# A change to a kernel

A Trainium2 kernel in raw Bass. Each change is traced through the code before it is run; then its result is given, and at the end why.

## The inputs

From the reference program:

~~~python
D_MODEL = 2048
BATCH = 1
SEQ = 512
DEPTH = 1
DEC_BATCH = 8
DEC_SEQ = 4
PAST_LEN = 4096
PAGE_SIZE = 128
HEAD_DIM = 128
N_META = 16
H_ATT = D_MODEL // 256
H_CONV = D_MODEL // 512
H_MLSTM = D_MODEL // 512
D_ATT = H_ATT * HEAD_DIM
D_CONV = H_CONV * HEAD_DIM
D_MLSTM = H_MLSTM * HEAD_DIM
D_MIX = D_ATT + D_CONV + D_MLSTM
CONV_WIDTH = 3
D_FF = 4 * D_MODEL
Q_BLOCK = 128
CHUNK = 128
D_IN = 3 * D_ATT + 3 * D_CONV + 4 * D_MLSTM + 2 * H_MLSTM
ALPHA = (2 * DEPTH) ** 0.25
BETA_INIT = (8 * DEPTH) ** -0.25
SB_SCALE = HEAD_DIM ** -0.5
SB_BIAS_INIT = -6.0
MLSTM_K_SCALE = HEAD_DIM ** -0.5
LN_EPS = 1e-5
RMS_EPS = 1e-6
kernel_name = 'hymba_sb_conv_mlstm_step'
_drawn_inputs = setup_inputs
def setup_inputs(seed: int = 0) -> dict:
    key = jax.random.key(seed)
    ks = jax.random.split(key, 23)
    f32 = jnp.float32
    n_pages = PAST_LEN // PAGE_SIZE
    n_phys = (DEC_BATCH * n_pages * 5) // 4
    def nrm(k, shape, scale=1.0):
        return jax.random.normal(k, shape, f32) * scale
    page_table = jax.random.permutation(ks[4], n_phys)[: DEC_BATCH * n_pages]
    page_table = page_table.reshape(DEC_BATCH, n_pages).astype(jnp.int32)
    return {
        'x_prompt': nrm(ks[0], (BATCH, SEQ, D_MODEL)),
        'x_sample': nrm(ks[1], (DEC_BATCH, DEC_SEQ, D_MODEL)),
        'cache_k': nrm(ks[2], (DEPTH, n_phys, PAGE_SIZE, H_ATT, HEAD_DIM)),
        'cache_v': nrm(ks[3], (DEPTH, n_phys, PAGE_SIZE, H_ATT, HEAD_DIM)),
        'page_table': page_table,
        'state_conv': nrm(ks[5], (DEPTH, DEC_BATCH, CONV_WIDTH - 1, D_CONV)),
        'state_C': nrm(ks[6], (DEPTH, DEC_BATCH, H_MLSTM, HEAD_DIM, HEAD_DIM), 0.1),
        'state_n': nrm(ks[7], (DEPTH, DEC_BATCH, H_MLSTM, HEAD_DIM), 0.1),
        'state_m': nrm(ks[8], (DEPTH, DEC_BATCH, H_MLSTM)),
        'meta_tokens': nrm(ks[9], (N_META, D_MODEL)),
        'w_in': nrm(ks[10], (DEPTH, D_MODEL, D_IN), D_MODEL ** -0.5),
        'sb_bias': SB_BIAS_INIT + nrm(ks[22], (DEPTH, H_ATT), 0.1),
        'conv_w': nrm(ks[11], (DEPTH, CONV_WIDTH, D_CONV), CONV_WIDTH ** -0.5),
        'b_i': nrm(ks[12], (DEPTH, H_MLSTM), 0.1),
        'b_f': 3.0 + nrm(ks[13], (DEPTH, H_MLSTM), 0.5),
        'g_mix': 1.0 + nrm(ks[14], (DEPTH, D_MIX), 0.05),
        'w_out': nrm(ks[15], (DEPTH, D_MIX, D_MODEL), BETA_INIT * D_MIX ** -0.5),
        'ln1_g': 1.0 + nrm(ks[16], (DEPTH, D_MODEL), 0.05),
        'ln1_b': nrm(ks[17], (DEPTH, D_MODEL), 0.02),
        'w_up': nrm(ks[18], (DEPTH, D_MODEL, D_FF), D_MODEL ** -0.5),
        'w_down': nrm(ks[19], (DEPTH, D_FF, D_MODEL), BETA_INIT * D_FF ** -0.5),
        'ln2_g': 1.0 + nrm(ks[20], (DEPTH, D_MODEL), 0.05),
        'ln2_b': nrm(ks[21], (DEPTH, D_MODEL), 0.02),
    }
def setup_inputs(seed=0):
    import zlib
    import numpy as np
    out = dict(_drawn_inputs(seed))
    spreads = {}
    factors = {'ln1_b': 2.687, 'ln2_b': 2.772}
    for name, (base, spread) in spreads.items():
        noise = np.random.default_rng([zlib.crc32(name.encode()), seed]).standard_normal(out[name].shape)
        drawn = base * np.exp(spread * noise) if base else spread * noise
        out[name] = __import__('jax').numpy.asarray(drawn.astype(out[name].dtype))
    for name, factor in factors.items():
        out[name] = (out[name] * factor).astype(out[name].dtype)
    return out
~~~

## The kernel

This version passes the check below. Parts that the changes do not touch are left out, as marked.

~~~python
import math
from contextlib import ExitStack
import concourse.bass as bass
from concourse import mybir
F32 = mybir.dt.float32
F32R = mybir.dt.float32r
I32 = mybir.dt.int32
ALU = mybir.AluOpType
ACT = mybir.ActivationFunctionType
P = 128
D = 2048
KT = D // P
KH = KT // 2
NMETA, SEQ = 16, 512
TP = NMETA + SEQ
NB, NQ = 8, 4
NS = NB * NQ
T = TP + NS
HALF = T // 2
NTT = 5
TAIL = T - 4 * P
TM = T - NMETA
HALF_M = TM // 2
TT = [(t * P, P if t < 4 else TAIL) for t in range(NTT)]
TTM = [(t * P, P if t < 4 else NS) for t in range(NTT)]
HA, HC, HM = 8, 4, 4
HD = 128
NPAGE, PAGE = 32, 128
# ... lines 29 to 35 left out
U_MQ, U_MK, U_MV, U_MO = (3 * HA + 3 * HC + i * HM for i in range(4))
U_GATE = U_MO + HM
COL_GATE = U_GATE * HD
class Chain:
    def __init__(self, eng, sem, base=0):
        self.eng, self.sem, self.base, self.n = eng, sem, base, 0
    def __call__(self, ins):
        self.n += 1
        ins.then_inc(self.sem, 1)
        self.eng.wait_ge(self.sem, self.base + self.n)
# ... lines 46 to 49 left out
def two(ap):
    return ap.rearrange("p (a b) -> p a b", a=2)
def page_of(eng, dram, pages, n):
    return bass.ds(eng.value_load(pages[0:1, bass.ds(n, 1)], min_val=0, max_val=dram["cache_k"].shape[1] - 1), 1)
# ... lines 54 to 58 left out
    return bass.AP(column.tensor, column.offset, [column.ap[0], [0, n]])
NSTEP = 8
NR = PAGE // 32
NJ = HA // 2
ROW = HA * HD
# ... lines 64 to 86 stand in the diff
def value_slot(m):
    return m % VR if m < LAST else (VR, VR + 1, 1, 2, 0)[(m - LAST) % (VR + EXTRA)]
def value_before(m):
    return next((n for n in range(m - 1, -1, -1) if value_slot(n) == value_slot(m)), None)
def value_fill(m):
    return 1 + sum(value_slot(n) == value_slot(m) for n in range(m))
def value_issue(m):
    n = value_before(m)
    return TAIL_SLOT - 2 if m in (LAST, LAST + 1) else (-1 if n is None else n // 2) + LAG
def without_meta(u):
    return u < U_K or U_BC <= u < U_CC or U_MQ <= u < U_MK or U_MO <= u < U_GATE
def half_columns(u, half):
# ... lines 99 to 106 stand in the diff
    keep["prj_sems"] = []
    RAW, WH, STAGE = 3, 3, 3
    XT = 4 * NTT
    with ExitStack() as ctx:
        def sb(name, shape, dt=F32):
            return ctx.enter_context(nc.sbuf_tensor("prj_" + name, shape, dt))
        def sem(name):
            keep["prj_sems"].append(nc.alloc_semaphore("prj_" + name))
            return keep["prj_sems"][-1]
        def ps(name, shape):
            return ctx.enter_context(nc.psum_tensor("prj_" + name, shape, F32))
        xh, xl = sb("xh", [P, KT, T], F32R), sb("xl", [P, KT, T], F32R)
        raw = [sb(f"raw{i}", [P, CK, 2 * P]) for i in range(RAW)]
        wh = [sb(f"wh{i}", [P, CK, 2 * P], F32R) for i in range(WH)]
        wl = [sb(f"wl{i}", [P, CK, 2 * P], F32R) for i in range(WH)]
        stage = [sb(f"stage{i}", [P, T]) for i in range(STAGE)]
# ... lines 123 to 127 left out
        fade, drop, enter = ig, lf, x1[:, 0:NS]
        small = spare[0:HM, 7 * T:7 * T + 96]
        cols = keep["cols"]
        b_col, e_col = (cols[:, i * NTT * HM:(i + 1) * NTT * HM].rearrange("p (t m) -> p t m", t=NTT) for i in range(2))
# ... lines 132 to 139 left out
        aT = base[:, 2 * NR * ROW:2 * NR * ROW + 1024].rearrange("p (s j w c) -> p s j w c", s=NSTEP, j=NJ, w=4)
# ... lines 141 to 143 left out
        page_of_row, lane, key_rows = (sb(x, [P, NB * NSTEP], I32) for x in ("page_of_row", "lane", "key_rows"))
        x_nat = [k_nat[t // 2][:, 2 * (t % 2):2 * (t % 2) + 2, :] for t in range(4)] + [v_nat[:, 0:2, :]]
        x_nat = [x.rearrange("p a n -> p (a n)") for x in x_nat]
        G = ps("G", [P, 4, 512])
        S = ps("S", [P, 2, 512])
        O, X = ps("O", [P, 512]), ps("X", [P, 512])
        BANKS = [G[:, i, :] for i in range(4)] + [S[:, 0, :], S[:, 1, :], O[:, :], X[:, :]]
        x_in = [sem(f"x_in{i}") for i in range(NTT)]
        raw_full = [sem(f"raw_full{i}") for i in range(RAW)]
        stored = [sem(f"stored{i}") for i in range(STAGE)]
        k_in = [sem(f"k_in{i}") for i in range(2)]
        v_in = [sem(f"v_in{i}") for i in range(VR)]
        (x_ps, xh_done, xl_done, scratch_out, hi_done, lo_done, unit0_done, chunk_done, evac_done, consts, small_in, pages_in,
         table_in, kt_done, q_done, qk_done, p_done, dve, a_done, aT_ps, aT_done, av_done, o_copied, oT_ps,
         o_taken, gate_in, gate_dve, gate_act, gate_ps, gate_out, att_in) = (sem(x) for x in (
             "x_ps xh_done xl_done scratch_out hi_done lo_done unit0_done chunk_done evac_done consts small_in pages_in "
             "table_in kt_done q_done qk_done p_done dve a_done aT_ps aT_done av_done o_copied oT_ps "
             "o_taken gate_in gate_dve gate_act gate_ps gate_out att_in").split())
        v_in += [sem(f"v_last{i}") for i in range(EXTRA)]
# ... lines 163 to 174 stand in the diff
                eng.wait_ge(lo_done, n - RAW + 1)
            if gate_chunk(n):
                k0 = 8 * (n - QCHUNK)
                src = w_in[:, k0:k0 + 8, COL_GATE + 8 - P:COL_GATE + 8]
# ... lines 179 to 185 stand in the diff
        def _(sp):
            meta, xp = dram["meta_tokens"], dram["x_prompt"][0]
            xs = dram["x_sample"].rearrange("b q d -> (b q) d")
            load_w(sp, 0)
            for t, (t0, r) in enumerate(TT):
                if t == 0:
                    sp.dma_start(x_nat[0][0:NMETA, :], meta).then_inc(x_in[0], 16)
                    sp.dma_start(x_nat[0][NMETA:P, :], xp[0:P - NMETA, :]).then_inc(x_in[0], 16)
                elif t < 4:
                    sp.dma_start(x_nat[t], xp[t0 - NMETA:t0 - NMETA + P, :]).then_inc(x_in[t], 16)
                else:
                    sp.dma_start(x_nat[4][0:NMETA, :], xp[SEQ - NMETA:SEQ, :]).then_inc(x_in[4], 16)
                    sp.dma_start(x_nat[4][NMETA:TAIL, :], xs).then_inc(x_in[4], 16)
            def load_v(m):
                if value_before(m) is not None:
                    sp.wait_ge(av_done, value_before(m) + 1)
                elif m >= LAST:
                    sp.wait_ge(kt_done, NB * NSTEP - 1)
                step, half = divmod(m, 2)
                b, s = divmod(step, NSTEP)
                for q in range(2):
                    src = dram["cache_v"][0][page_of(sp, dram, pages, b * NPAGE + 8 * (2 * half + q) + s)].rearrange("a t h d -> (a t) (h d)")
                    sp.dma_start(value(m, q), src).then_inc(v_in[value_slot(m)], 16)
            def load_gates():
                sp.wait_ge(qk_done, NB * NSTEP)
                is_stored(sp, U_GATE)
                gates = dram["prj_scratch"][U_GATE]
# ... lines 213 to 218 left out
            def load_heads():
                sp.wait_ge(kt_done, NB * NSTEP)
                sp.dma_start(bias8, every_partition(dram["sb_bias"], HA)).then_inc(att_in, 16)
                for h in range(2):
                    for j, u in enumerate((U_Q, U_K, U_V)):
                        is_stored(sp, u + h)
                        sp.dma_start(keep["heads"][h][j], dram["prj_scratch"][u + h]).then_inc(att_in, 16)
            for n in range(1, RAW):
                load_w(sp, n)
            sp.dma_start(pages[:, :], dram["page_table"].rearrange("(a b) n -> a (b n)", a=1)).then_inc(pages_in, 16)
# ... lines 229 to 235 stand in the diff
                if k == -QCHUNK:
                    sp.wait_ge(pages_in, 16)
# ... lines 238 to 245 stand in the diff
                    if value_issue(m) == k:
                        load_v(m)
                if k == TAIL_SLOT + 2:
                    load_heads()
# ... lines 250 to 253 left out
                sp.dma_start(dram["m_sample"][0].rearrange("b m -> m b"), small[:, 80:80 + NB]).then_inc(gate_out, 16)
            sp.wait_ge(gate_act, 3)
            sp.dma_start(dram["gate_scratch"][:, T:T + NS], enter).then_inc(gate_out, 16)
            sp.wait_ge(gate_out, 64)
# ... lines 258 to 264 stand in the diff
            G_.memset(ident[:, :], 0.0).then_inc(consts, 1)
            po.wait_ge(consts, 1)
            G_.affine_select(out=ident[:, :], in_=ident[:, :], compare_op=ALU.not_equal, fill=1.0, base=0,
                             pattern=[[-1, P]], channel_multiplier=1).then_inc(consts, 1)
# ... lines 269 to 274 left out
            for quarter in range(4):
                ins = G_.iota(lane[32 * quarter:32 * (quarter + 1), :], pattern=[[0, NB * NSTEP]], base=0, channel_multiplier=1)
# ... lines 277 to 283 left out
            with nc.allow_non_contiguous_dma("128 words"):
                bias = dram["sb_bias"]
                for j in range(NJ):
                    for w in range(4):
                        for g in range(2):
                            row = 32 * j + 8 * w + NQ * g
# ... lines 290 to 292 left out
            for n in range(NB * NSTEP):
                if n < 2:
                    po.wait_ge(chunk_done, 4 + 5 * n)
# ... lines 296 to 300 left out
            po.wait_ge(kt_done, NB * NSTEP)
# ... lines 302 to 312 left out
            G_.memset(mask_tail[0:NMETA, 512:TP], 1.0).then_inc(consts, 1)
# ... lines 314 to 316 left out
            G_.affine_select(out=mask_tail[:, 0:512], in_=mask_tail[:, 0:512], compare_op=ALU.is_ge, fill=0.0,
                             base=NMETA - 1, pattern=[[0, 512]], channel_multiplier=-1)
# ... lines 319 to 321 left out
        def _(pe):
            mm, tr = nc.tensor.matmul, nc.tensor.transpose
            pe.wait_ge(consts, 2)
            for t, (t0, r) in enumerate(TT):
                pe.wait_ge(x_in[t], 32 if t in (0, 4) else 16)
                for g in range(4):
# ... lines 328 to 330 left out
                        pe.wait_ge(xl_done, n - 7)
                    for k in range(4):
                        last = tr(BANKS[n % 8][:, k * r:(k + 1) * r], x_nat[t][0:r, (4 * g + k) * P:(4 * g + k + 1) * P],
                                  ident[0:r, 0:r])
# ... lines 335 to 365 stand in the diff
            def scores(k):
                b, s = divmod(k, NSTEP)
                pe.wait_ge(kt_done, k + 1)
                if s == 0:
# ... lines 370 to 378 left out
            def weigh(k):
                b, s = divmod(k, NSTEP)
# ... lines 381 to 383 left out
                for half in range(2):
                    m = 2 * k + half
                    pe.wait_ge(v_in[value_slot(m)], 32 * value_fill(m))
                    for q in range(2):
                        quarter = 2 * half + q
                        for j in range(NJ):
                            last = mm(O[32 * j:32 * j + 2 * NQ, 0:2 * HD], aT[:, s, j, quarter, :],
                                      value(m, q)[:, 2 * HD * j:2 * HD * (j + 1)],
                                      start=(s == 0 and quarter == 0), stop=(s == NSTEP - 1 and quarter == 3))
                    last.then_inc(av_done, 1)
            def turn(b, half):
                pe.wait_ge(a_done, b + 1)
                if b + half > 0:
                    pe.wait_ge(aT_done, 2 * b + half)
                if b > 1 and half == 0:
                    pe.wait_ge(o_taken, b - 1)
                for s in range(4):
                    last = tr(X[:, s * P:(s + 1) * P], prob[:, (4 * half + s) * P:(4 * half + s + 1) * P], ident[:, :])
                last.then_inc(aT_ps, 1)
# ... lines 403 to 408 left out
            def turn_gates():
                pe.wait_ge(p_done, 2 * NB)
                pe.wait_ge(gate_dve, 2)
                pe.wait_ge(gate_act, 3)
                for n, row in enumerate((gap, drop)):
                    for t, (t0, r) in enumerate(TT):
                        tr(S[0:r, 0, 64 * n + HM * t:64 * n + HM * (t + 1)], row[:, t0:t0 + r], ident[0:HM, 0:HM])
# ... lines 416 to 431 stand in the diff
                    turn_gates()
            turn_output(NB - 1)
        @block.scalar
        def _(ac):
            A = nc.scalar.activation
            def high(n):
                ac.wait_ge(raw_full[n % RAW], 16 * (n // RAW + 1))
                if n >= WH:
                    ac.wait_ge(chunk_done, n - WH + 1)
# ... lines 441 to 443 left out
            for x in stage:
                A(x[:, 0:NMETA], ident[:, 0:NMETA], ACT.Copy, scale=0.0)
            for n in range(XT):
                t, g = divmod(n, 4)
                t0, r = TT[t]
# ... lines 449 to 476 stand in the diff
                    ac.wait_ge(evac_done, HA)
                else:
                    ac.wait_ge(qk_done, NSTEP * b)
                for quarter in range(4):
                    for db in range(4):
                        out = qd[32 * quarter:32 * (quarter + 1), :, 0, db, 8 * quarter:8 * quarter + NQ]
                        row, j = out.ap[0], out.ap[1]
                        out = bass.AP(out.tensor, out.offset, [row, j, [4 * 32 + NQ, 2], [1, NQ]])
                        ins = A(out, qs[32 * db:32 * (db + 1), :, NQ * b:NQ * (b + 1)].rearrange("p (j g) q -> p j g q", g=2), ACT.Copy)
                ins.then_inc(q_done, 1)
            def probabilities(b, half):
                ac.wait_ge(qk_done, NSTEP * b + 4 * half + 4)
                if b == 0 and half == 0:
                    ac.wait_ge(small_in, 16 * 8 * NJ)
                if b > 0 and half == 0:
                    ac.wait_ge(aT_ps, 2 * b)
                A(prob[:, 512 * half:512 * (half + 1)].rearrange("p (s i r) -> p s r i", s=4, r=NR),
                  S[:, half, :].rearrange("p (s r i) -> p s r i", s=4, r=NR), ACT.Sigmoid, bias=brow[:, 0:1], scale=SCALE).then_inc(p_done, 1)
            def weights(b, half):
                ac.wait_ge(aT_ps, 2 * b + half + 1)
                if b > 0 and half == 0:
                    ac.wait_ge(av_done, 2 * NSTEP * b)
                A(aT[:, 4 * half:4 * half + 4, :, :, :].rearrange("p s j w c -> p (s j w c)"), X[:, :], ACT.Copy).then_inc(aT_done, 1)
            def output(b):
                ac.wait_ge(av_done, 2 * NSTEP * (b + 1))
                if b > 0:
                    ac.wait_ge(oT_ps, b)
                A(o_sb[:, :], O[:, 0:2 * HD], ACT.Copy).then_inc(o_copied, 1)
            loaded = RAW
            for k in range(-QCHUNK, NSLOT):
                b, s = divmod(k, NSTEP)
                late, turning = divmod(k - LAG, NSTEP)
                if s == 0 and 1 <= b <= NB:
# ... lines 510 to 532 stand in the diff
                if k == TAIL_SLOT + 3:
                    ac.wait_ge(gate_dve, 1)
                    A(lf, cf, ACT.Exp).then_inc(gate_act, 1)
                    ac.wait_ge(gate_act, 1)
                    A(x1, lf, ACT.Ln, bias=1.0).then_inc(gate_act, 1)
                if k == TAIL_SLOT + 4:
                    ac.wait_ge(gate_dve, 2)
                    A(drop, m_run, ACT.Exp, scale=-1.0)
                    A(enter, f[:, 0:NS], ACT.Exp)
                    A(small[:, 64:64 + NB], f[:, NQ - 1:NS:NQ], ACT.Exp).then_inc(gate_act, 1)
            output(NB - 1)
        @block.vector
        def _(dv):
# ... lines 546 to 569 left out
            def kept(b, half):
                dv.wait_ge(p_done, 2 * b + half + 1)
# ... lines 572 to 583 left out
            def take_output(b):
                dv.wait_ge(oT_ps, b + 1)
                for g in range(2):
                    src = X[:, g * HD:(g + 1) * HD].rearrange("p (j c) -> p j c", j=NJ)[:, :, NQ * g:NQ * (g + 1)]
# ... lines 588 to 625 left out
            for k in range(-QCHUNK, NSLOT):
                b, s = divmod(k, NSTEP)
                late, turning = divmod(k - LAG, NSTEP)
# ... lines 629 to 645 left out
def phase_mix(nc, dram, keep, rest):
# ... lines 647 to 649 left out
    with ExitStack() as ctx:
        def sb(name, shape, dt=F32):
            return ctx.enter_context(nc.sbuf_tensor("mix_" + name, shape, dt))
        def sem(name):
            return ctx.enter_context(nc.semaphore("mix_" + name))
        def ps(name, shape):
            return ctx.enter_context(nc.psum_tensor("mix_" + name, shape, F32))
# ... lines 657 to 671 left out
        cols = sb("cols", [P, 2 * NTT * HM + HM + HA])
# ... lines 673 to 690 left out
        first = [sum(wide[0:k]) for k in range(NTT)]
# ... lines 692 to 707 left out
        G = [ps(f"G{i}", [P, 2, 512]) for i in range(2)]
        B4, B5, B6, B7 = (ps(f"B{i}", [P, 512]) for i in range(4, 8))
        S45 = [B4, B5]
        AT = [G[0][:, i, :] for i in range(2)]
# ... lines 712 to 730 left out
        SPREAD = (G[1][:, 0, :], G[1][:, 1, :], B5, B6)
# ... lines 732 to 740 left out
        def _(sp):
# ... lines 742 to 771 left out
            for m in range(HM):
                sp.dma_start(m_row[:, m, :], every_partition(rows[m, 0:T], T)).then_inc(rows_in, 16)
                sp.dma_start(sbc[:, m, :], every_partition(rows[m, T:T + NS], NS)).then_inc(rows_in, 16)
            for u in range(2):
                sp.dma_start(w_raw[:, u, :, :], dram["w_out"][0][:, u * P:(u + 1) * P].rearrange("(k p) n -> p k n", p=P))\
                    .then_inc(w_in, 16)
# ... lines 778 to 783 left out
            sp.wait_ge(w_in, 32)
        @block.tensor
        def _(pe):
# ... lines 787 to 818 left out
            def turn(i):
                h, n = divmod(i, NTT)
                t = ORDER[n]
                r = TT[t][1]
                pe.wait_ge(a_done, i + 1)
                if i >= 2:
                    pe.wait_ge(aT_done, i - 1)
                if n == 0:
                    pe.wait_ge(kv_act, h + 1)
                    mm(B6[:, 320:320 + NS], along_row(tn[0:TAIL, h:h + 1], P), ident[0:TAIL, NMETA:TAIL], start=True, stop=True)
                for k in range(t + 1):
                    kr = TT[k][1]
                    last = tr(AT[i % 2][0:kr, k * r:(k + 1) * r], attn[i % 3][0:r, k * P:k * P + kr], ident[0:r, 0:r])
                last.then_inc(aT_ps, 1)
# ... lines 833 to 872 left out
            def similar(m, k):
                q_T, k_T, v_T, o_T = mls[m % 2]
                k0, kr = TT[k]
# ... lines 876 to 878 left out
                end = T if k == 4 else TP
# ... lines 880 to 885 left out
            def gather(m):
# ... lines 887 to 890 left out
                for t, (t0, r) in enumerate(TT):
                    if t < 4:
                        for k in range(t + 1):
                            k0 = TT[k][0]
                            mm(N[t], ws[k][:, t0 - k0:t0 - k0 + P], v[:, k, :], start=(k == 0), stop=(k == t))
                    else:
                        mm(N[4][0:TAIL, :], ws[4][0:TAIL, :], v[0:TAIL, 4, :], start=True, stop=False)
                        for k in range(4):
                            k0 = TT[k][0]
# ... lines 900 to 971 left out
            for h in range(KT):
                if h >= len(SPREAD):
                    pe.wait_ge(norm_done, h - len(SPREAD) + 1)
                out, row = SPREAD[h % len(SPREAD)][:, 0:HALF_M], root_row(h)
                mm(out, along_row(ident_r[:, row:row + 1], P), rs_hi[:, :], start=True, stop=False)
                mm(out, along_row(ident_r[:, row:row + 1], P), rs_lo[:, :], start=False, stop=True).then_inc(bc_ps, 1)
# ... lines 978 to 980 left out
        def _(ac):
            A = nc.scalar.activation
            step = Chain(ac, act)
            def sigmoid(i):
# ... lines 985 to 999 left out
                else:
                    bank = S45[(t + 1) % 2]
# ... lines 1002 to 1005 left out
            def copy_aT(i):
# ... lines 1007 to 1009 left out
                bank = AT[i % 2]
                ac.wait_ge(aT_ps, i + 1)
                if t == 4:
# ... lines 1013 to 1015 left out
                    A(attnT4[0:r, 4, :], bank[0:r, 4 * r:5 * r], ACT.Copy).then_inc(aT_done, 1)
# ... lines 1017 to 1043 left out
            def square(h):
                if h >= len(sq):
                    ac.wait_ge(sq_ps, 1)
                A(sq[h % len(sq)], hT[:, h, NMETA:T], ACT.Square).then_inc(sq_done, 1)
# ... lines 1048 to 1053 left out
            for m in range(HM):
# ... lines 1055 to 1070 left out
                if m == 2:
                    ac.wait_ge(w_in, 32)
# ... lines 1073 to 1096 left out
                for b in range(NB):
                    col = NMETA + NQ * b + NQ - 1
# ... lines 1099 to 1118 left out
            for c in range(2):
                A(sd[c], G[1][:, c, 0:HALF_M], ACT.Sqrt, scale=1.0 / HD, bias=eps[:, 0:1]).then_inc(sd_done, 1)
# ... lines 1121 to 1125 left out
        def _(dv):
            V = nc.vector
            step = Chain(dv, dve)
            step(V.tensor_copy(cols[:, :], keep["cols"]))
# ... lines 1130 to 1153 left out
            for i in range(ITEMS + 4):
# ... lines 1155 to 1161 left out
                if n == 3 and h < HA:
# ... lines 1163 to 1165 left out
                    V.tensor_tensor(hT[:, h, TP:T], own[:, :], B6[:, 256 + NMETA:256 + TAIL], ALU.add).then_inc(tail_done, 1)
# ... lines 1167 to 1187 left out
            def arguments(m, places):
                for n in places:
                    k = ML_ORDER[n]
                    k0, kr = TT[k]
                    end = T if k == 4 else TP
                    V.tensor_scalar(w[m % 2][k][0:kr, :], m_row[0:kr, m, k0:end], b_col[0:kr, k, m:m + 1], 0.0, ALU.add, ALU.min)\
                        .then_inc(e_arg, 1)
            def weights(m, n):
                k = ML_ORDER[n]
                k0, kr = TT[k]
                wk, out = w[m % 2][k], ws[k]
                dv.wait_ge(e_done, NTT * m + n + 1)
                if k == 4:
                    step(V.tensor_tensor(wk[0:kr, :], wk[0:kr, :], mask_tail_le[:, :], ALU.mult))
                else:
                    step(V.tensor_tensor(wk[:, 0:P], wk[:, 0:P], mask_le[:, :], ALU.mult))
                dv.wait_ge(sml_ps, 4 * m + max(n, 1))
                if k == 0:
                    V.tensor_tensor(out[:, 0:512], wk[:, 0:512], SCORE[0], ALU.mult)
                    ins = V.tensor_tensor(out[:, 512:TP], wk[:, 512:TP], B5[:, 0:NMETA], ALU.mult)
                else:
                    ins = V.tensor_tensor(out[0:kr, :], wk[0:kr, :], SCORE[k][0:kr, :], ALU.mult)
                ins.then_inc(w_done, 1)
# ... lines 1211 to 1288 left out
        def _(po):
# ... lines 1290 to 1314 left out
            for h in range(HA):
                po.wait_ge(kv_act, h + 1)
                for n, name in ((1, "k"), (0, "v")):
                    prompt, sample = dram[name + "_prompt"][0, 0], dram[name + "_sample"][0]
                    src = kvn[h % 2]
                    po.dma_start(prompt[0:512, h, :].rearrange("(t p) d -> p t d", p=P), src[:, n, 0:4, :]).then_inc(kv_out[h % 2], 16)
                    po.dma_start(prompt[512:TP, h, :], src[0:NMETA, n, 4, :]).then_inc(kv_out[h % 2], 16)
                    po.dma_start(sample[:, :, h, :].rearrange("b q d -> (b q) d"), src[NMETA:TAIL, n, 4, :]).then_inc(kv_out[h % 2], 16)
# ... lines 1323 to 1345 left out
NPASS = 2 * KT
# ... lines 1347 to 1352 left out
def phase_out(nc, dram, keep, big):
# ... lines 1354 to 1356 left out
    with ExitStack() as ctx:
# ... lines 1358 to 1370 left out
        def sem(name):
            return ctx.enter_context(nc.semaphore("out_" + name))
# ... lines 1373 to 1381 left out
        G = big["G"]
        R, SQ = G[3], G[2]
        SPREAD = [x[:, i, 0:HALF_M] for x in (R, SQ) for i in range(2)]
# ... lines 1385 to 1395 left out
        def _(sp):
            w_out = dram["w_out"][0].rearrange("(k p) n -> p k n", p=P)
            w_up = dram["w_up"][0].rearrange("(k p) n -> p k n", p=P)
            def load_w(n):
                src, u = (w_out, n % KT) if n < NPASS else (w_up, n - NPASS)
                for i, ks in enumerate(HALF_K):
                    sp.wait_ge(lo_done, 2 * (n - 2) + i + 1)
                    sp.dma_start(raw[n % 2][:, ks, :], src[:, ks, u * P:(u + 1) * P]).then_inc(raw_full[n % 2], 16)
            def load_x(j):
# ... lines 1405 to 1407 left out
                at = NMETA + c * HALF_M
# ... lines 1409 to 1439 left out
        def _(pe):
# ... lines 1441 to 1455 left out
            def spread(h):
                if h >= len(SPREAD):
                    pe.wait_ge(norm_done, h - len(SPREAD) + 1)
                row = along_row(ident_r[:, root_row(h):root_row(h) + 1], P)
                mm(SPREAD[h % len(SPREAD)], row, root_hi[:, :], start=True, stop=False)
                mm(SPREAD[h % len(SPREAD)], row, root_lo[:, :], start=False, stop=True).then_inc(bc_ps, 1)
# ... lines 1462 to 1697 left out
CH = 6
NBLK = DFF // (2 * P)
NUP = NBLK - 2
NCHK = NUP // CH
NPAIR = KT // 2
def phase_ff(nc, dram, keep, big):
    xh, xl, raw, ring_h, ring_l, y, G = (big[x] for x in ("xh", "xl", "raw", "ring_h", "ring_l", "y", "G"))
# ... lines 1705 to 1717 left out
    with ExitStack() as ctx:
        def sem(name):
            return ctx.enter_context(nc.semaphore("ff_" + name))
        u2 = keep["small"][:, 0:FB * TM].rearrange("p (a n) -> p a n", a=FB)
        HI, LO = xh + big["th"], xl + big["tl"]
# ... lines 1723 to 1727 left out
        def over(name, shape, at, dt=F32):
# ... lines 1729 to 1735 left out
        SUMS = ("T1", "T3", "T2", "T4")
        COMBOS = 7
# ... lines 1738 to 1755 left out
        X = [[G[2 * i + d // 2][:, d % 2, :] for d in range(DOWN)] for i in range(2)]
# ... lines 1757 to 1779 left out
        def part(slot, kp):
# ... lines 1781 to 1803 left out
        def weights_in(g, role):
            if g < NUP:
                return raw_full[role], 16 * (g + 2)
            place, times = five_at(g, role)
# ... lines 1808 to 1814 left out
        def block_u(b, k, c):
            at = 4 + 2 * (1 - k) + c
# ... lines 1817 to 1821 left out
        def sum_of(b, name):
            at = SUMS.index(name)
# ... lines 1824 to 1832 left out
        def _(sp):
# ... lines 1834 to 1842 left out
            def load_role(g, role):
# ... lines 1844 to 1847 left out
                k0, cols = 1 + CH * chunk, slice((2 * p + role // 2) * P, (2 * p + role // 2 + 1) * P)
                landed, to = five_full[five_at(g, role)[0]], weights_of(g, role)
                if in_halves(g, role):
                    for i in range(2):
                        sp.dma_start(to[:, :, P * i:P * (i + 1)], w_pairs[:, role % 2, k0 + i:k0 + CH:2, cols]).then_inc(landed, 16)
                else:
                    sp.dma_start(to.rearrange("p a (b n) -> p (a b) n", n=P), w_pairs[:, role % 2, k0:k0 + CH, cols]).then_inc(landed, 16)
# ... lines 1855 to 1861 left out
            def fill_window(chunk, n, j):
                at = 2 * COMBOS * chunk + 2 * n + j
# ... lines 1864 to 1967 left out
            for d in range(DOWN):
                sp.dma_start(ys[:, QUARTERS[d]], out_s[NS * d:NS * (d + 1), :]).then_inc(stored, 16)
            for t in range(NT - 1):
                sp.wait_ge(end_dve, DVE_AT[f"out {t}"])
                sp.dma_start(yp[tokens(t), :], out[t]).then_inc(stored, 16)
            for d in range(DOWN):
                sp.wait_ge(end_dve, DVE_AT[f"out 3.{d}"])
                sp.dma_start(yp[tokens(3), QUARTERS[d]], out[3][:, QUARTERS[d]]).then_inc(stored, 16)
            for q in range(4):
                sp.wait_ge(raw_full[q], 16 * NBLK)
            sp.wait_ge(stored, 16 * (DOWN + NT - 1 + DOWN))
        @block.tensor
        def _(pe):
# ... lines 1981 to 2012 left out
            def seven(g):
                banks, wide = banks_of(g), g < NUP
                v = g - NUP
                for n, (role, x) in enumerate(PRODUCTS):
# ... lines 2017 to 2031 left out
                    if wide:
                        hi, lo, nk = HI[x], LO[x], KH
                    else:
# ... lines 2035 to 2037 left out
                        at = 2 * COMBOS * chunk + 2 * n
                        hi, lo = (window[:, (at + j) % NSLOTS, :, :] for j in range(2))
                        nk = CH
# ... lines 2041 to 2060 left out
            def down_last(base):
# ... lines 2062 to 2064 left out
                for t in range(NT):
                    if t >= 2:
                        pe.wait_ge(end_dve, DVE_AT[f"centre {t - 2}"])
                    for d in range(DOWN):
# ... lines 2069 to 2073 left out
                        bank = X[t % 2][d]
# ... lines 2075 to 2095 left out
        def _(ac):
            A = nc.scalar.activation
            def high(n, src, wide=True):
# ... lines 2099 to 2104 left out
                A(ring(ring_h, n, wide), src, ACT.Copy).then_inc(hi_done, 1)
            def take(m, out):
                A(two(out), G[m][:, :, 0:HALF_M], ACT.Copy).then_inc(copied, 1)
# ... lines 2108 to 2140 left out
            def copy(out, bank, g, n):
                ac.wait_ge(up_done, product_at(g, n))
                A(out, bank, ACT.Copy).then_inc(copied, 1)
# ... lines 2144 to 2165 left out
            for g in range(NUP):
                b, banks = block_of(g), banks_of(g)
# ... lines 2168 to 2217 left out
        def _(dv):
            V = nc.vector
            def low(n, src, wide=True):
                dv.wait_ge(hi_done, n + 1)
                V.tensor_tensor(ring(ring_l, n, wide), src, ring(ring_h, n, wide).bitcast(F32), ALU.subtract).then_inc(lo_done, 1)
            def relu_square(x):
                V.scalar_tensor_tensor(x, x, 0.0, x, ALU.max, ALU.mult).then_inc(relu_done, 1)
            def add_first(t):
                dv.wait_ge(down_ps, t + 1)
                out = two(y[:, first_tile(t), :])
                V.scalar_tensor_tensor(out, G[2 + t % 2][:, :, 0:HALF_M], 1.0 / ALPHA, out, ALU.mult, ALU.add).then_inc(y_done, 1)
# ... lines 2229 to 2316 left out
            for g in range(NUP):
                b, banks = block_of(g), banks_of(g)
# ... lines 2319 to 2340 left out
            def to_y(out, src):
                V.scalar_tensor_tensor(out, src, 1.0 / ALPHA, out, ALU.mult, ALU.add).then_inc(y_done, 1)
# ... lines 2343 to 2347 left out
            for v in range(NVISIT):
                g = NUP + v
                p, banks = v % NPAIR, banks_of(g)
# ... lines 2351 to 2444 left out
            for d, cols in enumerate(QUARTERS):
                if d == 3:
                    root(3)
                V.scalar_tensor_tensor(out[3][:, cols], X[1][d], mv[:, 4:5], gain[:, cols], ALU.subtract, ALU.mult).then_inc(end_dve, 1)
# ... lines 2449 to 2475 left out
def phase_mlp(nc, dram, keep):
    with ExitStack() as ctx:
# ... lines 2478 to 2485 left out
            tiles = [nc.alloc_sbuf_tensor_at(f"big_x{n}{i}", [P, KH, HALF_M], F32R, offset=big["at"] + (at + j) * COMBO)[:, :, :]
                     for i, at in enumerate(COMBO_AT)]
            big["x" + n], big["t" + n] = tiles[0:4], tiles[4:7]
        big["G"] = [ctx.enter_context(nc.psum_tensor(f"big_G{i}", [P, 2, 512], F32)) for i in range(4)]
# ... lines 2490 to 2499 left out
def program(nc, dram):
    with ExitStack() as ctx:
        def sb(name, shape, dt=F32):
            return ctx.enter_context(nc.sbuf_tensor(name, shape, dt))
# ... lines 2504 to 2528 left out
def kernel(**inputs):
# ... lines 2530 to 2533 left out
    arrays, dram = {}, {}
# ... lines 2535 to 2537 left out
        dram[name] = nc.dram_tensor("in_" + name, a.shape, mybir.dt.from_np(a.dtype), kind="ExternalInput").ap()
    for name, shape in _OUTS:
        dram[name] = nc.dram_tensor("out_" + name, shape, F32, kind="ExternalOutput").ap()
    dram["x_scratch"] = nc.dram_tensor("x_scratch", (2, P, KT, T), F32, kind="Internal").ap()
    dram["prj_scratch"] = nc.dram_tensor("prj_scratch", (NUNIT, P, T), F32, kind="Internal").ap()
# ... lines 2543 to 2548 left out
~~~

## The check

Each version is built for the chip and then run in the instruction-level simulator with its race detector on. The run must end, and the outputs must be finite and agree with the reference within bounds. A version can fail by a data race, a semaphore race, a deadlock, NaN or inf, wrong values, a read of memory that it has not written, or a refusal by the build. The simulator fills memory that was never written with NaN and refuses most reads of bytes that still belong to an earlier tile. The race detector takes semaphore waits and drains, with what follows from them, as order. Queue order serves between TensorE's matmuls and transposes, except in the row-tile case below; on another engine it does not order a compute instruction's write after an earlier compute instruction's read, whatever the distance. It also counts as data races, when nothing orders them, two engines on one PSUM bank and 32-partition quadrant, reads included; two matmuls from different row tiles of one tiling mode into one bank and quadrant; and two Pool instructions in which different Q7 cores both read or both write the same 16 partitions, the cores being counted from each operand's start partition. A wait on an engine's compute instruction covers its earlier compute instructions. Most reads of SBUF or PSUM bytes last written under another tensor's name are refused, padding included.

## Change 1, to the kernel above

~~~diff
--- before.py
+++ after.py
@@ -64,23 +64,29 @@
 NUNIT = 53
 GATE_ROW = 120
 CK = 4
-NCHUNK = 4 * (NUNIT // 2) + 2
-QCHUNK = 4 * (HA // 2)
+NQPAIR = HA // 2
+QCHUNK = 4 * NQPAIR
+NWHOLE = 4 * (NUNIT // 2) + 2
+NCHUNK = NWHOLE + QCHUNK
+GATE_AT = HA
+NPLACE = NUNIT + HA
 LAG = NSTEP + 1
 NSLOT = NB * NSTEP + LAG
-LIGHT = 4
+LIGHT = 8
 TAIL_SLOT = NB * NSTEP
 def first_chunk(k):
     if k <= LAG:
         return QCHUNK + k
-    if k <= NB * NSTEP + 1:
-        return QCHUNK + LAG + (NCHUNK - QCHUNK - LAG - LIGHT) * (k - LAG) // (NB * NSTEP + 1 - LAG)
-    return NCHUNK - LIGHT + LIGHT * (k - NB * NSTEP - 1) // (LAG - 1)
+    if k <= TAIL_SLOT + 1:
+        whole = 3 * (NWHOLE - QCHUNK - LAG)
+        work = (whole + 2 * (QCHUNK - LIGHT)) * (k - LAG) // (TAIL_SLOT + 1 - LAG)
+        return QCHUNK + LAG + work // 3 if work <= whole else NWHOLE + (work - whole) // 2
+    return NCHUNK - LIGHT + LIGHT * (k - TAIL_SLOT - 1) // (LAG - 1)
 def chunks_of(k):
     return range(max(0, first_chunk(k)), min(NCHUNK, first_chunk(k + 1)))
 def pair_and_part(n):
     return divmod(n if n < QCHUNK else n - 2, 4)
-SPILL_AT = 7
+SPILL_EVERY = 6
 NLOAD = 2 * NB * NSTEP
 LAST = NLOAD - 2 * NSTEP
 VR, EXTRA = 3, 2
@@ -99,8 +105,23 @@
     if without_meta(u):
         return slice(NMETA + half * HALF_M, NMETA + (half + 1) * HALF_M)
     return slice(half * HALF, (half + 1) * HALF)
-def place(u):
-    return HA if u == U_GATE else u if u < HA else u + 1
+def pair_units(p):
+    return 2 * (p - NUNIT // 2 if p >= NUNIT // 2 else p)
+def pair_halves(p):
+    return (1,) if p < NQPAIR else (0, 1) if p < NUNIT // 2 else (0,)
+def pair_banks(p, j):
+    if p < NQPAIR:
+        return (2 * j + 1 - p % 2,)
+    return (2 * j, 2 * j + 1) if p < NUNIT // 2 else (2 * j + p % 2,)
+def place(p, j):
+    return 2 * p + j + (1 if p >= NQPAIR else 0)
+def pair_of_place(n):
+    return divmod(n if n < GATE_AT else n - 1, 2)
+def places_of(u):
+    if u == U_GATE:
+        return (GATE_AT,)
+    p, j = divmod(u, 2)
+    return (place(p, j), place(p + NUNIT // 2, j)) if u < HA else (place(p, j),)
 def phase_project(nc, dram, keep):
     ident, qs, o_dec = (keep[x] for x in ("ident", "qs", "o_dec"))
     base = keep["base"]
@@ -163,12 +184,14 @@
         block = ctx.enter_context(nc.Block())
         def gate_chunk(n):
             return QCHUNK <= n < QCHUNK + 2
-        def unit_chunks(u):
-            return QCHUNK + 2 if u == U_GATE else 4 * (u // 2) + 4 + (2 if u >= HA else 0)
+        def chunks_until(n):
+            p, j = pair_of_place(n)
+            return QCHUNK + 2 if n == GATE_AT else 4 * p + 4 + (2 if p >= NQPAIR else 0)
         def ending(k):
-            return [u for u in range(NUNIT) if unit_chunks(u) - 1 in chunks_of(k)]
+            return [n for n in range(NPLACE) if chunks_until(n) - 1 in chunks_of(k)]
         def is_stored(eng, u):
-            eng.wait_ge(stored[place(u) % STAGE], 16 * (place(u) // STAGE + 1))
+            for n in places_of(u):
+                eng.wait_ge(stored[n % STAGE], 16 * (n // STAGE + 1))
         w_in = dram["w_in"][0].rearrange("(k p) n -> p k n", p=P)
         def load_w(eng, n):
             if n >= RAW:
@@ -179,7 +202,8 @@
                 out = flat(raw[n % RAW][:, :, :]).rearrange("p (k n) -> p k n", k=8)
             else:
                 p, part = pair_and_part(n)
-                src = w_in[:, CK * part:CK * part + CK, 2 * P * p:2 * P * (p + 1)]
+                col = P * pair_units(p)
+                src = w_in[:, CK * part:CK * part + CK, col:col + 2 * P]
                 out = raw[n % RAW][:, :, :]
             eng.dma_start(out, src).then_inc(raw_full[n % RAW], 16)
         @block.sync
@@ -229,7 +253,7 @@
             def spill_x(n):
                 half, g = divmod(n, 4)
                 sp.wait_ge(xl_done, XT)
-                sp.wait_ge(chunk_done, SPILL_AT + n)
+                sp.wait_ge(chunk_done, first_chunk(LAG + SPILL_EVERY * n))
                 sp.dma_start(dram["x_scratch"][half][:, 4 * g:4 * g + 4, :], (xl if half else xh)[:, 4 * g:4 * g + 4, :].bitcast(F32))\
                     .then_inc(scratch_out, 16)
             for k in range(-QCHUNK, NSLOT):
@@ -238,8 +262,8 @@
                     sp.wait_ge(x_ps, XT)
                     for m in range(VR):
                         load_v(m)
-                if 0 <= k + QCHUNK < 8:
-                    spill_x(k + QCHUNK)
+                if k >= LAG and (k - LAG) % SPILL_EVERY == 0 and (k - LAG) // SPILL_EVERY < 8:
+                    spill_x((k - LAG) // SPILL_EVERY)
                 if k == TAIL_SLOT:
                     load_gates()
                 for m in range(VR, NLOAD):
@@ -258,7 +282,7 @@
             sp.wait_ge(att_in, 112)
             sp.wait_ge(scratch_out, 16 * 8)
             for i in range(STAGE):
-                sp.wait_ge(stored[i], 16 * len(range(i, NUNIT, STAGE)))
+                sp.wait_ge(stored[i], 16 * len(range(i, NPLACE, STAGE)))
         @block.gpsimd
         def _(po):
             G_ = nc.gpsimd
@@ -335,31 +359,41 @@
                     last.then_inc(x_ps, 1)
             pe.wait_ge(xh_done, XT)
             pe.wait_ge(xl_done, XT)
-            def product_of(n, u, j, nk, width, k0, first, end):
+            def product_of(n, u, j, halves, banks, nk, width, k0, first, end):
                 w_hi = flat(wh[n % WH][:, :, :]).rearrange("p (k n) -> p k n", k=nk)
                 w_lo = flat(wl[n % WH][:, :, :]).rearrange("p (k n) -> p k n", k=nk)
                 m = slice(j * P, (j + 1) * P) if width == 2 * P else slice(0, P)
-                for half in range(2):
+                for half, bank in zip(halves, banks):
                     cols = half_columns(u, half)
-                    out = G[:, 2 * j + half, 0:cols.stop - cols.start]
+                    out = G[:, bank, 0:cols.stop - cols.start]
                     for k in range(nk):
                         mm(out, w_hi[:, k, m], xh[:, k0 + k, cols], start=(first and k == 0), stop=False)
                         mm(out, w_hi[:, k, m], xl[:, k0 + k, cols], start=False, stop=False)
                         last = mm(out, w_lo[:, k, m], xh[:, k0 + k, cols], start=False, stop=(end and k == nk - 1))
                 return last
+            def bank_free(p, j):
+                if p == NQPAIR:
+                    pe.wait_ge(evac_done, GATE_AT + 1)
+                elif p >= 2 and (p < NQPAIR or p >= NUNIT // 2 + 2):
+                    pe.wait_ge(evac_done, place(p - 2, j) + 1)
+                elif p == NUNIT // 2 + 1:
+                    pe.wait_ge(evac_done, place(p - 2, j) + 1)
+                elif p > NQPAIR:
+                    pe.wait_ge(evac_done, place(p - 1, j) + 1)
             def chunk(n):
                 pe.wait_ge(lo_done, n + 1)
                 if gate_chunk(n):
                     g = n - QCHUNK
                     if g == 0:
-                        pe.wait_ge(evac_done, HA - 1)
-                    product_of(n, U_GATE, 0, 8, P, 8 * g, g == 0, g == 1).then_inc(chunk_done, 1)
+                        pe.wait_ge(evac_done, place(NQPAIR - 1, 0) + 1)
+                    product_of(n, U_GATE, 0, (0, 1), (0, 1), 8, P, 8 * g, g == 0, g == 1).then_inc(chunk_done, 1)
                 else:
                     p, part = pair_and_part(n)
                     for j in range(2):
-                        if part == 0 and p > 0:
-                            pe.wait_ge(evac_done, place(U_GATE) + 1 if 2 * p == HA else place(2 * (p - 1) + j) + 1)
-                        last = product_of(n, 2 * p + j, j, CK, 2 * P, CK * part, part == 0, part == 3)
+                        if part == 0:
+                            bank_free(p, j)
+                        last = product_of(n, pair_units(p) + j, j, pair_halves(p), pair_banks(p, j), CK, 2 * P, CK * part,
+                                          part == 0, part == 3)
                         if part == 3 and j == 0:
                             last.then_inc(unit0_done, 1)
                     last.then_inc(chunk_done, 1)
@@ -416,16 +450,20 @@
                 tr(S[0:NB, 0, 32:32 + HM], small[:, 64:64 + NB], ident[0:HM, 0:HM]).then_inc(gate_ps, 1)
             for k in range(-QCHUNK, NSLOT):
                 b, s = divmod(k - LAG, NSTEP)
-                if b >= 0 and s == 0:
+                if b > 0 and s == 0:
                     turn(b, 0)
                 for n in chunks_of(k):
                     chunk(n)
-                if b >= 0 and s == 0:
+                if b == 0 and s == 0:
+                    turn(b, 0)
+                if b > 0 and s == 0:
                     turn(b, 1)
                 if b > 0 and s == 1:
                     turn_output(b - 1)
                 if 0 <= k < NB * NSTEP:
                     scores(k)
+                if b == 0 and s == 0:
+                    turn(b, 1)
                 if b >= 0:
                     weigh(k - LAG)
                 if k == TAIL_SLOT + 5:
@@ -449,28 +487,37 @@
                 ac.wait_ge(x_ps, n + 1)
                 A(xh[:, 4 * g:4 * g + 4, t0:t0 + r], BANKS[n % 8][:, 0:4 * r].rearrange("p (k r) -> p k r", k=4),
                   ACT.Copy).then_inc(xh_done, 1)
-            def evac(u):
-                if u % 2 == 0 and u != U_GATE:
-                    ac.wait_ge(unit0_done, u // 2 + 1)
+            def evac(n):
+                p, j = pair_of_place(n)
+                if n == GATE_AT or j == 1:
+                    ac.wait_ge(chunk_done, chunks_until(n))
                 else:
-                    ac.wait_ge(chunk_done, unit_chunks(u))
-                at = half_columns(u, 0).start
-                banks = G[:, 2 * (u % 2):2 * (u % 2) + 2, 0:(T - at) // 2]
-                if u < HA:
-                    A(qs[:, u, :], G[:, 2 * (u % 2) + 1, HALF_M - NS:HALF_M], ACT.Copy)
-                n = place(u)
+                    ac.wait_ge(unit0_done, p + 1)
                 if n >= STAGE:
                     ac.wait_ge(stored[n % STAGE], 16 * (n // STAGE))
-                out = two(stage[n % STAGE][:, at:T])
+                row = stage[n % STAGE]
+                u = U_GATE if n == GATE_AT else pair_units(p) + j
+                if u >= HA:
+                    at = half_columns(u, 0).start
+                    first = 0 if n == GATE_AT else 2 * j
+                    out, banks = two(row[:, at:T]), G[:, first:first + 2, 0:(T - at) // 2]
+                else:
+                    half, bank = pair_halves(p)[0], pair_banks(p, j)[0]
+                    out, banks = row[:, half_columns(u, half)], G[:, bank, 0:HALF_M]
+                    if half == 1:
+                        A(qs[:, u, :], G[:, bank, HALF_M - NS:HALF_M], ACT.Copy)
                 if U_MO <= u < U_GATE:
                     ins = A(out, banks, ACT.Sigmoid)
                 else:
                     ins = A(out, banks, ACT.Copy, scale=(SCALE if U_MK <= u < U_MV else 1.0))
                 ins.then_inc(evac_done, 1)
-            def store(u):
-                n = place(u)
+            def store(n):
+                p, j = pair_of_place(n)
+                u = U_GATE if n == GATE_AT else pair_units(p) + j
+                half = pair_halves(p)
+                cols = slice(0, T) if n == GATE_AT or len(half) == 2 else slice(NMETA + HALF_M, T) if half == (1,) else slice(0, NMETA + HALF_M)
                 ac.wait_ge(evac_done, n + 1)
-                ac.dma_start(dram["prj_scratch"][u], stage[n % STAGE][:, :]).then_inc(stored[n % STAGE], 16)
+                ac.dma_start(dram["prj_scratch"][u][:, cols], stage[n % STAGE][:, cols]).then_inc(stored[n % STAGE], 16)
             def queries(b):
                 if b == 0:
                     ac.wait_ge(xl_done, XT)
@@ -510,23 +557,25 @@
                     probabilities(b - 1, 1)
                 if s == 0 and 0 <= b < NB:
                     queries(b)
-                if late >= 0 and turning == 0:
-                    if late > 0:
-                        output(late - 1)
+                if late > 0 and turning == 0:
+                    output(late - 1)
                     weights(late, 0)
                 if s == 4 and 0 <= b < NB:
                     probabilities(b, 0)
                 ahead = list(chunks_of(k + 1))
                 for n in ahead[0:1]:
                     high(n)
-                if late >= 0 and turning == 0:
+                for n in ending(k):
+                    evac(n)
+                if late > 0 and turning == 0:
                     weights(late, 1)
-                for u in ending(k):
-                    evac(u)
                 for n in ahead[1:]:
                     high(n)
-                for u in ending(k):
-                    store(u)
+                for n in ending(k):
+                    store(n)
+                if late == 0 and turning == 0:
+                    for half in range(2):
+                        weights(0, half)
                 while loaded < min(NCHUNK, first_chunk(k + 2) + RAW):
                     load_w(ac, loaded)
                     loaded += 1
~~~

### Trace

1. Hunks in order.
- Constants: `NQPAIR` 4, `QCHUNK` 16, `NWHOLE` 106, `NCHUNK` 122, `GATE_AT` 8, `NPLACE` 61, `LIGHT` 8; new `first_chunk`.
- Helpers for pairs, halves, banks and places.
- `chunks_until`, `ending` and `is_stored` now work by place.
- `load_w` columns use `pair_units`.
- `spill_x` gets new slots and a new `chunk_done` wait.
- The final `stored` counts use `NPLACE`.
- PE: `product_of` takes halves and banks; new `bank_free`; at slot 9 the order of `turn`, `chunk` and `scores` changes.
- ACT: `evac` and `store` by place with column slices; `weights` moves past `evac`.

2. Schedule. first_chunk(9)=25. From there the work is 259*(k-9)//56. k=10 gives 26, k=11 gives 28, k=61 gives 240→105, k=62 gives 245→107, k=63 gives 109, k=64 gives 111, k=65 gives 259→114. After that it is k+49, so k=73 gives 122. It is monotone and joins `NCHUNK - LIGHT` = 114. Chunks 106..121 map through n-2 to pairs 26..29, whose `pair_units` are 0, 2, 4, 6, so Q columns are loaded a second time.

3. Coverage of Q. Pairs 0..3 compute half 1 (columns 288:560) and pairs 26..29 half 0 (16:288). Each is 272 fp32, within a bank. `qs` comes from bank columns 240:272 of half 1, tokens 528..559, the samples. Places are u for the first half and u+53 for the second; the gate is 8, and place(29,1)=60. The 61 places are each used once.

4. Do PSUM banks collide? Pair 0 uses banks 1, 3; pair 1 uses 0, 2; pair 2 uses 1, 3 after `place(p - 2, j) + 1`; pair 3 uses 0, 2 likewise. The gate writes banks 0, 1 after evac_done 7: place 6 read bank 0, place 4 read bank 1. Pair 4 waits for 9, which covers place 7 on bank 2. Pairs 5..26 wait for p-1. Pair 27 waits for place(25,j), the last reader of banks 1, 3, since pair 26 took 0, 2. Pairs 28 and 29 wait on p-2. Every reuse has its evacuation in front, and each bank's group has its own `start`.

5. The first pair follows the x transposes, which used the same banks. `pe.wait_ge(xh_done, XT)` and `pe.wait_ge(xl_done, XT)` still stand before it.

6. Does `evac` wait for the right product? j=0 waits `unit0_done` p+1, one increment per pair. j=1 waits chunk_done 4p+4 (+2 from pair 4), as the chunks run. Places rise with chunks, so evac_done n+1 means place n is done. `queries(0)` needs evac_done 8: chunk 15 is in slot -1, whose ending holds places 6 and 7, before slot 0.

7. Stage ring. `evac(n)` waits `stored[n % STAGE]` at 16*(n//3). A slot ends at most one pair (or the gate alone in slot 1), so the awaited store was issued in an earlier slot. One DMA is in flight per semaphore, so no mixed increments meet a wait.

8. Store columns. Half 1 stores 288:560, half 0 stores 0:288. Is 0:16 written? Each stage had `A(x[:, 0:NMETA], ..., scale=0.0)`, and later units write there too. At places 53..60 it holds leftovers of mLSTM V units (places 45..48 sit in slots 0, 1, 2, 0), so the meta columns of Q become finite values of ordinary size where they were zeros. Do they reach an output? Query columns 0..15 give attention results for meta tokens. The norm reads `hT[:, h, NMETA:T]`, and the MQ units already hold such leftovers. Magnitudes near 1 do not invite overflow. Part of the attention code is left out, but the printed lines keep those query rows out of the results.

9. Readers of the scratch. `load_heads` at slot 66 waits through `is_stored` on both places, for u=0 also 53 (stored[2] ≥ 288), for u=1 54 (stored[0] ≥ 304). Pair 26 ends with chunk 109 in slot 63. The remaining heads are covered by SP's final waits over `NPLACE`: 21, 20 and 20 stores.

10. Spill. At slots 9, 15, ..., 51 SP waits chunk_done first_chunk(k), that is, slots before k. Does PE need an SP value load that is issued later? weigh in slot k-1 needs m up to 2k-19, whose predecessor 2k-22 gives issue slot k-2. It was issued before the spill. The last spill is at 51, before the special tail values. xh and xl are only read, and the 128 count is awaited at the end.

11. Weight ring with denser slots. Slot 64 has three chunks, 111..113. In slot 63 ACT runs high(111), evac of pair 26, then high(112) and high(113); the last waits chunk_done 111, chunk 110, which is in slot 63 and needs only evac place(25,j), done in slot 61. In slot 61, high(107) waits 105 (chunk 104) before evac of pair 25; chunk 106 waits for that evac, which needs only chunk 105. `load_w` after slot 63 reaches chunk 116 and waits lo_done 114, whose highs are issued. That much runs on the printed lines; DVE's loop is left out.

12. Slot 9. PE: chunk 25, turn(0,0), scores(9), turn(0,1), weigh(0). ACT: high(26), evac of pair 5 (chunk_done 26), high(27), stores, weights(0,0), weights(0,1). turn(0,0) comes after the chunk that evac wants; turn(0,1) waits aT_done 1, which weights(0,0) gives from aT_ps 1. scores(9) waits kt_done 10, and no printed wait ties that to a turn. weigh(0) comes after both turns, with its `aT_done` wait left out. No cycle appears.

13. Slots 17, 25, ..., 65. PE: turn(b,0), chunks, turn(b,1). ACT: output(b-1), weights(b,0), high, evac, weights(b,1). The evac wants chunks that PE issues before turn(b,1), so both queues agree. turn(b,1) overwrites X only after aT_done 2b+1.

14. The tail. Slots 66..72 have one chunk each. Pair 28 ends at 117 in slot 68, pair 29 at 121 in slot 72, whose chunk precedes weigh(63). Final `output` and `turn_output` follow. The gate steps depend on place 8, stored long before.

15. Weighing. The riskiest new access is the half-0 store and its second fill of a bank, closed by `bank_free` and by the two-place `is_stored`. The leftover meta columns are finite and not used. Residual risk lies in left-out DVE waits. The forecast is that the check is passed.

Verdict before the run: it passes the check (chance of passing: 84 in 100).

### Result

The version passed the check. It also gave the right result on a Trainium2 chip.

## Why change 1 passed

A near version deadlocked:

~~~text
DeadlockException: Deadlock detected!
simulate(): machine quiescent with 44 timeline(s) still parked — deadlock:
  core 0 I-13804: parked on SemWait { wait: SyncWait { sync_type: semaphore, id: 135, ant_name: Some("prj_aT_ps"), wait_mode: sem_ge_imm, wait_value: Some(10), wait_reg: None }, receive_overhead_ns: 8 }
  core 0 I-14670: parked on SemWait { wait: SyncWait { sync_type: semaphore, id: 131, ant_name: Some("prj_qk_done"), wait_mode: sem_ge_imm, wait_value: Some(42), wait_reg: None }, receive_overhead_ns: 7 }
[cut]
~~~

From that version to this one:

~~~diff
--- before.py
+++ after.py
@@ -79,7 +79,7 @@
         return QCHUNK + k
     if k <= TAIL_SLOT + 1:
-        whole = 2 * (NWHOLE - QCHUNK - LAG)
-        work = (whole + QCHUNK - LIGHT) * (k - LAG) // (TAIL_SLOT + 1 - LAG)
-        return QCHUNK + LAG + work // 2 if work <= whole else NWHOLE + work - whole
+        whole = 3 * (NWHOLE - QCHUNK - LAG)
+        work = (whole + 2 * (QCHUNK - LIGHT)) * (k - LAG) // (TAIL_SLOT + 1 - LAG)
+        return QCHUNK + LAG + work // 3 if work <= whole else NWHOLE + (work - whole) // 2
     return NCHUNK - LIGHT + LIGHT * (k - TAIL_SLOT - 1) // (LAG - 1)
 def chunks_of(k):
@@ -489,10 +489,12 @@
                   ACT.Copy).then_inc(xh_done, 1)
             def evac(n):
-                ac.wait_ge(chunk_done, chunks_until(n)) if n == GATE_AT or pair_of_place(n)[1] == 1 else \
-                    ac.wait_ge(unit0_done, pair_of_place(n)[0] + 1)
+                p, j = pair_of_place(n)
+                if n == GATE_AT or j == 1:
+                    ac.wait_ge(chunk_done, chunks_until(n))
+                else:
+                    ac.wait_ge(unit0_done, p + 1)
                 if n >= STAGE:
                     ac.wait_ge(stored[n % STAGE], 16 * (n // STAGE))
                 row = stage[n % STAGE]
-                p, j = pair_of_place(n)
                 u = U_GATE if n == GATE_AT else pair_units(p) + j
                 if u >= HA:
@@ -564,8 +566,8 @@
                 for n in ahead[0:1]:
                     high(n)
+                for n in ending(k):
+                    evac(n)
                 if late > 0 and turning == 0:
                     weights(late, 1)
-                for n in ending(k):
-                    evac(n)
                 for n in ahead[1:]:
                     high(n)
~~~

The weak place is a turning slot in which one pair of chunks ends and the next begins. There PE issues `turn(b, 0)`, the chunks, then `turn(b, 1)`. For pairs 5 to 26 a chunk with part 0 waits in `bank_free` for `evac_done` of the previous pair.

In the near version ACT ran `weights(late, 1)` before `evac(n)`. Its `first_chunk` gives 73 at slot 41 and 75 at slot 42. So the slot holds chunk 73 (pair 17, part 3) and chunk 74 (pair 18, part 0). Chunk 74 needs the evacuation of pair 17. That stands behind `weights(4, 1)`, which waits for `prj_aT_ps` 10, and `turn(4, 1)`, behind chunk 74, gives it. The message shows exactly that value. The parked wait for `prj_qk_done` 42 is likely a consequence, since `scores(41)` is never reached.

The new divisor leaves only chunk 74 in slot 41, but moves the meeting to slot 25: chunk 49 is pair 11, part 3, and chunk 50 is pair 12, part 0. What closes it is `evac(n)` in front of `weights(late, 1)`. The evacuation needs only chunk 49, which comes before `turn(2, 1)`. The new divisor with the old order was not run. The rule follows from the code's in-order queues and waits.

The trace in hindsight. Step 13 decided it: PE issues the chunks that `evac` wants before `turn(b, 1)`, and ACT now evacuates before `weights(b, 1)`. It argues this for all turning slots and does not name chunks 49 and 50 of slot 25, which make the order necessary. Step 15 ranks the half-0 store as the riskiest access instead. Steps 8, 11 and 12 rested partly on left-out attention code, the vector loop and the unseen waits in `scores` and `weigh`. The pass settles these doubts for the simulator, and the separate correct result on Trainium2 supports them on the chip.

To carry over. When a change re-spreads work over slots, list for each slot where two engines hand results both ways which pair ends and which begins there, and check that the evacuation stands before any wait on an instruction queued behind the new pair's first chunk.
